# A change to a kernel

A Trainium2 kernel in Tile for eight cores. Each change is traced through the code before it is run; then its result is given, and at the end why.

## The inputs

From the reference program:

~~~python
D_MODEL = 2048
BATCH = 1
SEQ = 256
DEPTH = 2
GRID_W = 64
CTX_LEN = 256
N_MIXERS = 2
N_ATTN_LAYERS = (DEPTH + N_MIXERS - 1) // N_MIXERS
N_FOURIER_LAYERS = DEPTH // N_MIXERS
HEAD_DIM = 64
VALUE_DIM = 2 * HEAD_DIM
N_HEADS = D_MODEL // VALUE_DIM
Q_WIDTH = N_HEADS * 2 * HEAD_DIM
ATTN_WIDTH = N_HEADS * VALUE_DIM
ATTN_SCALE = HEAD_DIM ** -0.5
Q_BLOCK = 128
ROPE_THETA = 10000.0
ROPE_FREQS = HEAD_DIM // 4
FOURIER_GROUPS = 8
FOURIER_WIDTH = D_MODEL
FOURIER_GROUP_DIM = FOURIER_WIDTH // FOURIER_GROUPS
FFN_HIDDEN = ((8 * D_MODEL // 3 + 255) // 256) * 256
RMS_EPS = 1e-6
kernel_name = 'hybrid_diffattn_fnet_dit_trunk'
_drawn_inputs = setup_float32
def setup_float32(seed: int = 0) -> dict:
    key = jax.random.key(0)
    ks = jax.random.split(key, 16)
    nrm = jax.random.normal
    D = D_MODEL
    return {
        'x': nrm(ks[0], (BATCH, SEQ, D), jnp.float32),
        'c': nrm(ks[1], (BATCH, D), jnp.float32),
        'ctx': nrm(ks[2], (BATCH, CTX_LEN, D), jnp.float32),
        'c_ctx': nrm(ks[3], (D,), jnp.float32),
        'mod_w': nrm(ks[4], (DEPTH, D, 6 * D), jnp.float32) * (0.5 * D ** -0.5),
        'mod_b': 0.01 * nrm(ks[5], (DEPTH, 6 * D), jnp.float32),
        'norm_g': 1.0 + 0.05 * nrm(ks[6], (DEPTH, 4, D), jnp.float32),
        'ffn_w_gu': nrm(ks[7], (DEPTH, D, 2 * FFN_HIDDEN), jnp.float32) * D ** -0.5,
        'ffn_w_down': nrm(ks[8], (DEPTH, FFN_HIDDEN, D), jnp.float32) * FFN_HIDDEN ** -0.5,
        'attn_w_qkv': nrm(ks[9], (N_ATTN_LAYERS, D, 2 * Q_WIDTH + ATTN_WIDTH), jnp.float32) * D ** -0.5,
        'attn_w_o': nrm(ks[10], (N_ATTN_LAYERS, ATTN_WIDTH, D), jnp.float32) * ATTN_WIDTH ** -0.5,
        'attn_lambda': 0.1 * nrm(ks[11], (N_ATTN_LAYERS, 4, HEAD_DIM), jnp.float32),
        'attn_subln_g': 1.0 + 0.05 * nrm(ks[12], (N_ATTN_LAYERS, VALUE_DIM), jnp.float32),
        'four_w_in': nrm(ks[13], (N_FOURIER_LAYERS, D, FOURIER_WIDTH), jnp.float32) * D ** -0.5,
        'four_w_out': nrm(ks[14], (N_FOURIER_LAYERS, FOURIER_WIDTH, D), jnp.float32) * FOURIER_WIDTH ** -0.5,
    }
def setup_float32(seed=0):
    import zlib
    import numpy as np
    out = dict(_drawn_inputs(seed))
    spreads = {}
    factors = {}
    for name, (base, spread) in spreads.items():
        noise = np.random.default_rng([zlib.crc32(name.encode()), seed]).standard_normal(out[name].shape)
        drawn = base * np.exp(spread * noise) if base else spread * noise
        out[name] = __import__('jax').numpy.asarray(drawn.astype(out[name].dtype))
    for name, factor in factors.items():
        out[name] = (out[name] * factor).astype(out[name].dtype)
    return out
def setup_inputs():
    return {k: jnp.asarray(v).astype(jnp.bfloat16) for k, v in setup_float32(0).items()}
~~~

## The kernel

This version passes the check below. Parts that the changes do not touch are left out, as marked.

~~~python
import math
from contextlib import ExitStack
import numpy as np
import ml_dtypes
from concourse import mybir
import concourse.bass as bass
D = 2048
EPS = 1e-6
GROUPS = [list(range(8))]
def input_shard_spec():
    c = ("core_a", "core_b", "hbm")
    return {
# ... lines 13 to 19 left out
    bf = ml_dtypes.bfloat16
# ... lines 21 to 44 left out
def kernel(tc, ins, outs):
    nc = tc.nc
    bf = mybir.dt.bfloat16
# ... lines 48 to 50 left out
    AX = mybir.AxisListType
# ... lines 52 to 70 left out
    with ExitStack() as es:
        wp = es.enter_context(tc.sbuf_pool(name="w", bufs=7))
        cp = es.enter_context(tc.sbuf_pool(name="c", bufs=1))
        wk = es.enter_context(tc.sbuf_pool(name="wk", bufs=2))
        ap_ = es.enter_context(tc.sbuf_pool(name="act", bufs=1))
        pm = es.enter_context(tc.psum_pool(name="pm", bufs=8))
        es.enter_context(tc.manual_schedule())
        def wtile():
            return wp.tile([128, 16, 256], bf, name="w8", tag="w8")
        inflight = []
        def load(t, src, on=None, eng=None):
# ... lines 82 to 88 left out
        def dyn(src, c, s, lo, n):
            return src.rearrange("(k p) (s c) -> p k s c", p=128, c=c)[:, :, s, bass.ds(pid * (c // 8) + lo, n)]
        def load_k(w, src, on=None, parts=4):
            n = 16 // parts
            return [load(w[:, i * n : i * n + n], src[:, i * n : i * n + n], on if i == 0 else None) for i in range(parts)]
        def warm(n):
            ps = pm.tile([128, 384], f32, name="warm", tag="ps")
            for _ in range(n):
                nc.tensor.matmul(ps[:], lhsT=ident, rhs=cst[:], start=True, stop=True)
        def pe_tr(dst, src):
            nc.tensor.transpose(dst, src, ident)
# ... lines 100 to 112 stand in the diff
            nsent[0] += 1
            inc = cc.remote_dma_broadcast_einops(dst, src, remote_sem=sem, repeat="R p f -> S p R f")
            gate(cc.last_trigger, on)
            cc.wait_inc(sem, inc, acquire=[dst])
        xin = wk.tile([128, 1024], bf, name="xin", tag="k2", bufs=4)
        dummy = cp.tile([1, 2], f32, name="dummy")
        nc.vector.memset(dummy[:], 0.0)
        nc.scalar.activation(dummy[:, 0:1], dummy[:, 1:2], ACT.Square)
        for w, nm, eng, pd in ((0, "x", None, pid), (1, "ctx", nc.scalar, pida)):
            for hf in range(2):
                load(xin[64 * hf + 32 * w : 64 * hf + 32 * w + 32, :],
                     ins[nm][0, bass.ds(pd * 32, 32), 1024 * hf : 1024 * hf + 1024], eng=eng)
        modw = {}
        def load_mod(i, s, on=None, parts=4):
            modw[i, s] = wtile()
            return load_k(modw[i, s], dyn(ins["mod_w"][i], 2048, s, 0, 256), on, parts)
# ... lines 129 to 150 left out
        nc.vector.scalar_tensor_tensor(junk[:, 512:1024], xin[:, 512:1024], 1.0, xin[:, 512:1024], ALU.mult, ALU.mult,
                                       accum_out=ss[:, 1:2])
# ... lines 153 to 179 left out
        xpay = [wk.tile([128, 2, 8, 32], bf, name=f"xpay{w}", tag="k1", bufs=8) for w in range(2)]
# ... lines 181 to 183 left out
        def mod_thunks(i, s):
            ps = pm.tile([128, 2, 2], f32, name="mod_ps", tag="ps")
            w = modw[i, s]
            def mm(q, k):
                nc.tensor.matmul(ps[:, q, :], lhsT=w[:, k, 128 * q : 128 * q + 128], rhs=cT[:, k::16],
                                 start=(k == 0), stop=(k == 15))
            return ps, [lambda q=q, k=k: mm(q, k) for q in range(2) for k in range(16)]
        def mod_mm(i, s):
            ps, th = mod_thunks(i, s)
            for f in th:
                f()
            return ps
        def mod_scale(dst, i, s, gi, j=0, ps=None):
            ps = ps if ps is not None else mod_mm(i, s)
            t = cp.tile([128, 2], f32, name=f"ms{i}{s}{j}")
            nc.vector.scalar_tensor_tensor(t[:], ps[:, :, j], 1.0, b_own(i, s), ALU.add, ALU.add)
            nc.vector.scalar_tensor_tensor(dst, t[:], SQD, g_own(i, gi), ALU.mult, ALU.mult)
            return ps
        def mod_shift(dst, i, s, ps=None):
            ps = ps if ps is not None else mod_mm(i, s)
            return ps, nc.vector.tensor_tensor(dst, ps[:, :, 0], b_own(i, s), ALU.add)
        def mod_gate(i, s, gi, ps=None):
            a = cp.tile([128, 2], f32, name=f"gate{i}{s}")
            ps = ps if ps is not None else mod_mm(i, s)
            t = cp.tile([128, 2], f32, name=f"mg{i}{s}")
            nc.vector.tensor_tensor(t[:], ps[:, :, 0], b_own(i, s), ALU.add)
            nc.vector.scalar_tensor_tensor(a[:], t[:], SQD, g_own(i, gi), ALU.mult, ALU.mult)
            return a
        def weave(main, small, every=1, at=0):
            o, it = [], iter(small)
            for i, f in enumerate(main):
                o.append(f)
                if i >= at and (i - at) % every == 0:
                    g = next(it, None)
                    if g is not None:
                        o.append(g)
            return o + list(it)
        pay0 = cp.tile([128, 8], f32, name="pay0")
        p_sc = mod_scale(pay0[:, 0:2], 0, 1, 0)
        mod_scale(pay0[:, 4:6], 0, 1, 0, j=1, ps=p_sc)
        p_sh, _ = mod_shift(pay0[:, 2:4], 0, 0)
        last0 = nc.vector.tensor_tensor(pay0[:, 6:8], p_sh[:, :, 1], b_own(0, 0), ALU.add)
        wq, wk_, wv = wtile(), wtile(), wtile()
        qkv = ins["attn_w_qkv"][0]
        wqs = dyn(qkv, 2048, 0, 0, 256)
        load(wq[:, 0:4], wqs[:, 0:4], xready)
        load(wq[:, 4:8], wqs[:, 4:8], last0)
        load(wq[:, 8:12], wqs[:, 8:12])
        load(wq[:, 12:16], wqs[:, 12:16])
        rope = ap_.tile([128, 2, 256], f32, name="rope", tag="rv")
        load(rope[:], rope_d[:, :, :])
        dk = load_k(wk_, dyn(qkv, 2048, 1, 0, 256))
        xal = HB[1][:].rearrange("p a r f -> p (a r f)").rearrange("p (r f) -> p r f", r=8)
        xacv = HB[2][:].rearrange("p a r f -> p (a r f)").rearrange("p (r f) -> p r f", r=8)
        hTc = wtile()
        nc.gpsimd.memset(hTc[:, 0, 0:1], 0.0)
        send(xal, xpay[0][:].rearrange("p h j t -> p (h j t)"))
        send(m0, pay0[:])
        send(rmsall[:], rms0[:])
        send(xacv, xpay[1][:].rearrange("p h j t -> p (h j t)"), on=dk[0])
        load_k(wv, dyn(qkv, 2048, 2, 0, 256))
        xown = ap_.tile([128, 2, 256], bf, name="xown")
        for t in range(2):
            load(xown[:, t, :], ins["x"][0, 128 * t : 128 * t + 128, bass.ds(pid * 256, 256)])
        lamt = cp.tile([128, 256], bf, name="lamt")
        load(lamt[:], ins["attn_lambda"].rearrange("a b c -> (a b c)").partition_broadcast(128))
        for s in (4, 3, 2):
# ... lines 251 to 259 stand in the diff
            tiles = []
            for m in range(0, 6, 2):
                w = wtile()
                for j in range(2):
                    mm = m + j
                    n = 128 if mm < 5 else 64
                    for r0_ in (0, 4):
                        load(w[0:n, 8 * j + r0_ : 8 * j + r0_ + 4, :],
# ... lines 268 to 276 stand in the diff
            d = dst[:, c, :].rearrange("p (r t) -> p r t", r=8)
            sc, sh = m0[:, R, col + q : col + q + 1], m0[:, R, col + 2 + q : col + 3 + q]
            if eng == 0:
                nc.vector.tensor_scalar(d, src, sc, sh, ALU.mult, ALU.add)
            else:
                nc.scalar.activation(d, src, ACT.Identity, scale=sc, bias=sh)
        for c in range(16):
            h_chunk(1 if c % 3 == 2 else 0, hTl, xal, c, 0)
        qp = pm.tile([128, 2, 256], f32, name="qp", tag="ps")
        kp = pm.tile([128, 2, 256], f32, name="kp", tag="ps")
# ... lines 287 to 294 left out
        def rope_apply(ps, raw, dst, sc):
# ... lines 296 to 298 left out
            t1 = wk.tile([128, 2, 256], f32, name="t1", tag="k2", bufs=4)
            t2 = wk.tile([128, 2, 256], f32, name="t2", tag="k2", bufs=4)
            nc.vector.scalar_tensor_tensor(t1[:], ps[:], sc, rope[:, 0:1, :].to_broadcast([128, 2, 256]), ALU.mult, ALU.mult)
            nc.vector.tensor_tensor(t2[:], rp[:], rope[:, 1:2, :].to_broadcast([128, 2, 256]), ALU.mult)
            nc.vector.tensor_tensor(dst, t1[:], t2[:], ALU.add)
        kT = ap_.tile([128, 2, 512], bf, name="kT")
        qT = ap_.tile([128, 2, 256], bf, name="qT", tag="qu")
        for k in range(16):
            head_mm(qp, wq, hTl, k)
        rawq = rope_raw(qp, ASCL)
        rmsb = wk.tile([128, 8], bf, name="rmsb")
        nc.vector.tensor_copy(rmsb[:], rmsall[:, :, 0])
        rbp = pm.tile([128, 8, 32], f32, name="rbp", tag="ps")
        for R in range(8):
            nc.tensor.matmul(rbp[:, R, :], lhsT=rmsb[:, R : R + 1].to_broadcast([128, 128]), rhs=ident[:, 0:32],
# ... lines 314 to 322 stand in the diff
                rope_apply(qp, rawq, qT[:], ASCL)
            head_mm(kp, wk_, hTl, k)
        for c in range(16):
            h_chunk(1 if c % 3 == 2 else 0, hTc, xacv, c, 4)
        rawk = rope_raw(kp, 1.0)
        lprod = cp.tile([128, 2, 64], f32, name="lprod")
        lam4 = lamt[:].rearrange("p (a b d) -> p a b d", a=2, b=2)
        nc.vector.tensor_tensor(lprod[:], lam4[:, :, 0, :], lam4[:, :, 1, :], ALU.mult)
        lsum = cp.tile([128, 2], f32, name="lsum")
        nc.vector.reduce_sum(lsum[:], lprod[:], AX.X)
        lexp = cp.tile([128, 2], f32, name="lexp")
# ... lines 334 to 346 left out
        oready = []
# ... lines 348 to 365 left out
                p = wk.tile([128, 512], bf, name=f"p{c}", tag="k1", bufs=8)
# ... lines 367 to 399 left out
        def at_n(T, op, orr):
            on = wk.tile([128, 2, 128], bf, name="on", tag="s5", bufs=12)
# ... lines 402 to 407 left out
        def flat(t):
            return t.rearrange("p a b -> p (a b)")
# ... lines 410 to 430 left out
        nc.scalar.activation(V[:, 2:4, :], vp1[:], ACT.Copy)
        tpo = pm.tile([128, 2, 2, 128], bf, name="tpo", tag="ps")
        for q in range(2):
            for t in range(2):
                pe_tr(tpo[:, q, t, :], xown[:, t, 128 * q : 128 * q + 128])
# ... lines 436 to 451 stand in the diff
        xx = wk.tile([128, 2, 256], bf, name="xx")
        nc.gpsimd.tensor_tensor(xx[:], xb[:], xb[:], ALU.mult)
        def run(mms, hooks=None):
            for i, f in enumerate(mms):
                if hooks and i in hooks:
                    hooks[i]()
                f()
            if hooks and len(mms) in hooks:
                hooks[len(mms)]()
        def proj(parts):
            yp = [pm.tile([128, 128], f32, name="yp", tag="ps") for _ in range(2)]
            n = len(parts)
            def mm(idx, q):
                w, mv = parts[idx]
                nc.tensor.matmul(yp[q][:], lhsT=w[:, 128 * q : 128 * q + 128], rhs=mv, start=(idx == 0), stop=(idx == n - 1))
            return yp, [lambda i=i, q=q: mm(i, q) for i in range(n) for q in range(2)]
        twos = cp.tile([128, 1], bf, name="twos")
# ... lines 469 to 477 stand in the diff
                self.xx1 = wk.tile([128, 2, 256], bf, name="xx")
                self.h = [dict(), dict()]
                self.r1b = wk.tile([128, 1, 256], bf, name="r1b")
                self.sy = wk.tile([128, 2], f32, name="sy")
                self.ry = wk.tile([128, 2], bf, name="ry")
                self.r1 = wk.tile([128, 2], bf, name="r1")
                nc.gpsimd.memset(self.hN[:, :, 129:130], 0.0)
            def small(self, nm):
                return wk.tile([128, 2, 128], bf, name=nm, tag="s5", bufs=12)
# ... lines 487 to 495 stand in the diff
                for j, (sq, v) in enumerate(parts):
                    for q in range(2):
                        nc.tensor.matmul(stp[:, j : j + 1], lhsT=sq[:, q, :], rhs=v, start=(q == 0), stop=(q == 1))
                stb = wk.tile([128, n], f32, name=nm)
                return stp, stb
# ... lines 501 to 513 stand in the diff
                stp, stb = self.sums("st2", [(self.xx[:, :, 128 * T : 128 * T + 128], ones[:, 0:1]),
                                             (d["zz"], ones[:, 0:1]), (d["xz"], twos[:])])
                nc.vector.tensor_copy(stb[:], stp[:])
                send(sta[:, self.idx, T, :, 1:4], stb[:])
            def b1a(self, T):
                d = self.h[T]
                nc.vector.reduce_sum(self.sy[:, T : T + 1], sta[:, self.idx, T, :, 0], AX.X)
                nc.gpsimd.tensor_tensor(self.ry[:, T : T + 1], self.sy[:, T : T + 1], mhalf[:, 0:1], ALU.pow)
            def b1b(self, T):
                d = self.h[T]
                d["ryb"] = wk.tile([128, 1, 128], bf, name="ryb")
                bp = pm.tile([128, 128], f32, name="bp", tag="ps")
                nc.tensor.matmul(bp[:], lhsT=self.ry[:, T : T + 1].to_broadcast([128, 128]), rhs=ident, start=True, stop=True)
                nc.vector.tensor_copy(d["ryb"][:, 0, :], bp[:])
            def b2a(self, a=0, b=2):
                h = slice(a, b)
                S = wk.tile([128, 2, 3], f32, name="S")[:, h]
                nc.vector.reduce_sum(S, sta[:, self.idx, h, :, 1:4].rearrange("p t r s -> p t s r"), AX.X)
                qy = wk.tile([128, 2], f32, name="qy")[:, h]
                nc.vector.reciprocal(qy, self.sy[:, h])
                e = wk.tile([128, 2], f32, name="e")[:, h]
                nc.vector.tensor_tensor(e, self.ry[:, h], S[:, :, 2], ALU.mult)
                nc.vector.tensor_tensor(qy, S[:, :, 1], qy, ALU.mult)
                nc.vector.scalar_tensor_tensor(e, S[:, :, 0], D * EPS, e, ALU.add, ALU.add)
                nc.vector.tensor_tensor(e, e, qy, ALU.add)
                nc.gpsimd.tensor_tensor(self.r1[:, h], e, mhalf[:, h], ALU.pow)
            def b2b(self, a=0, b=2):
                bp = pm.tile([128, 256], f32, name="bp", tag="ps")
                for T in range(a, b):
# ... lines 543 to 548 stand in the diff
                zv = zbuf[:, T].rearrange("p r (q t) -> p (r q) t", q=2)
                t = {}
                CG = [slice(0, 2), slice(2, 4), slice(4, 8), slice(8, 12), slice(12, 16)]
                def mul(g):
                    n = CG[g].stop - CG[g].start
                    t[g] = wk.tile([128, n, 128], bf, name="tt", tag="k1", bufs=8)
# ... lines 555 to 570 stand in the diff
            def late(self, T):
# ... lines 572 to 583 stand in the diff
                return v.rearrange("p (a t) -> p a t", a=2)[:, :, 0:128]
# ... lines 585 to 598 stand in the diff
                nc.vector.scalar_tensor_tensor(a[0:n, :], g[0:n, :], bias[0:n, 0:1], sg[0:n, :], ALU.add, ALU.mult)
# ... lines 600 to 608 stand in the diff
            run([lambda m=m, k=k, s=s: mm(b3[m], m, k, s, 0, 129, k == 0, False)
                 for k in range(16) for m in range(3) for s in range(2)], hooks0)
            n = 0
            for m in range(3):
                run([lambda k=k, s=s: mm(b3[m], m, k, s, 130, 258, False, k == 15)
                     for k in range(16) for s in range(2)], hooks1[m])
                if m > 0:
                    evac(m - 1, b3[m - 1])
                    early[m - 1]()
            evac(2, b3[2])
# ... lines 619 to 625 stand in the diff
            return [(dn[m // 2][0 : MW[m], 8 * (m % 2) + R, :], hall[m][0 : MW[m], R, 128 * T : 128 * T + 128])
                    for m in ms for R in range(8)]
# ... lines 628 to 634 stand in the diff
        y1, mms = proj(wo_parts(1))
        c0 = P1.c(0)
        run(mms, {10: lambda: (P1.s1(0), P1.s1b(0)), 28: lambda: (P1.s2(0), P1.shift_vec())})
        P1.a(1, y1)
        P1.b1a(0)
# ... lines 640 to 699 stand in the diff
        def fin_T(t0, t1, hooks={}):
            up = pm.tile([128, 2, t1 - t0], f32, name="up", tag="ps")
            for k in range(16):
                if k in hooks:
                    hooks[k]()
                for q in range(2):
                    nc.tensor.matmul(up[:, q, :], lhsT=fin[:, k, 128 * q : 128 * q + 128], rhs=P2.hN[:, k, t0:t1],
                                     start=(k == 0 and q == 0), stop=(k == 15 and q == 1), skip_group_check=True)
            return up
        def fin_u(T, up):
            ts = slice(128 * T, 128 * T + 128)
            ur = wk.tile([128, 2, 128], f32, name="ur", tag="k1", bufs=8)
            nc.vector.tensor_tensor(ur[:], up[:, :, 0:128], P2.r1b[:, :, ts].to_broadcast([128, 2, 128]), ALU.mult)
            for q in range(2):
                nc.vector.tensor_scalar(uT[:, q, ts], ur[:, q, :], fbias[:, q : q + 1], None, ALU.add)
        def fin_v(T):
            ts = slice(128 * T, 128 * T + 128)
            vps = [pm.tile([128, 256], f32, name="vps", tag="ps") for _ in range(2)]
            for j in range(2):
                for q in range(2):
                    nc.tensor.matmul(vps[j][:], lhsT=uT[:, q, ts], rhs=dft[:, q, 256 * j : 256 * j + 256],
                                     start=(q == 0), stop=(q == 1))
            nc.scalar.activation(vb[:, T, 0:256], vps[0][:], ACT.Copy)
# ... lines 723 to 744 stand in the diff
            n = 0
            for t in range(2):
                for part, mat in ((0, 0), (1, 2)):
                    for m in range(2):
                        nc.tensor.matmul(fp[:, m, :], lhsT=vb[:, t, 256 * part + 128 * m : 256 * part + 128 * m + 128],
                                         rhs=dft[:, t, 256 * mat + 128 * K : 256 * mat + 128 * K + 128],
                                         start=(n == 0), stop=(n == 7), skip_group_check=True)
                        n += 1
            if K == 0:
                nc.scalar.activation(fT[K][:], fp[:], ACT.Copy)
# ... lines 755 to 770 stand in the diff
        y1, mms = proj(fo_parts(1))
        c0 = P3.c(0)
        run(mms, {10: lambda: (P3.s1(0), P3.s1b(0)), 28: lambda: (P3.s2(0), P3.shift_vec())})
        P3.a(1, y1)
        P3.b1a(0)
# ... lines 776 to 807 stand in the diff
            for j in range(2):
# ... lines 809 to 850 stand in the diff
~~~

## The check

Each version is built for the chip and then run in the instruction-level simulator with its race detector on. The run must end, and the outputs must be finite and agree with the reference within bounds. A version can fail by a data race, a semaphore race, a deadlock, NaN or inf, wrong values, a read of memory that it has not written, or a refusal by the build. The simulator fills memory that was never written with NaN and refuses most reads of bytes that still belong to an earlier tile. Tile gives a tile its slot at its first write; tiles of one tag take their slots in the order in which the code first writes them, while other ready work may be reordered; a deadlock over slots is found when the kernel is built. The race detector takes semaphore waits and drains, with what follows from them, as order. Queue order serves between TensorE's matmuls and transposes, except in the row-tile case below; on another engine it does not order a compute instruction's write after an earlier compute instruction's read, whatever the distance. It also counts as data races, when nothing orders them, two engines on one PSUM bank and 32-partition quadrant, reads included; two matmuls from different row tiles of one tiling mode into one bank and quadrant; and two Pool instructions in which different Q7 cores both read or both write the same 16 partitions, the cores being counted from each operand's start partition. A wait on an engine's compute instruction covers its earlier compute instructions. Most reads of SBUF or PSUM bytes last written under another tensor's name are refused, padding included.

## Change 1, to the kernel above

~~~diff
--- before.py
+++ after.py
@@ -100,13 +100,14 @@
         HB = [ap_.tile([128, 2, 8, 256], bf, name=f"hb{j}") for j in range(3)]
         hall = [HB[m // 2][:, m % 2] for m in range(6)]
         zbuf = ap_.tile([128, 2, 8, 256], bf, name="zbuf")
+        xbuf = ap_.tile([128, 8, 512], bf, name="xbuf")
         sta = cp.tile([128, 4, 2, 8, 4], f32, name="sta")
         mm_ = cp.tile([128, 4, 8, 8], f32, name="mm_")
         m0, m1, m2, m3 = [mm_[:, j] for j in range(4)]
         rmsall = cp.tile([128, 8, 1], f32, name="rmsall")
         cc = es.enter_context(tc.collective(
             replica_groups=GROUPS,
-            shared_outs=[b[:] for b in HB] + [zbuf[:], sta[:], mm_[:], rmsall[:]], sems=50))
+            shared_outs=[b[:] for b in HB] + [zbuf[:], xbuf[:], sta[:], mm_[:], rmsall[:]], sems=56))
         nsent = [0]
         def send(dst, src, on=None):
             sem = cc.sems[nsent[0]]
@@ -251,9 +252,15 @@
             load_mod(0, s)
         wo = wtile()
         load_k(wo, ins["attn_w_o"][0].rearrange("(k p) n -> p k n", p=128))
-        def load_gu(i, lo, n, s, on=None):
-            w = ap_.tile([128, 16, n], bf, name=f"gu{lo}", tag=f"gu{lo}", bufs=2)
-            load_k(w, dyn(ins["ffn_w_gu"][i], 5632, s, lo, n), on, parts=8 if lo == 0 else 4)
+        def load_gu(i, s, on=None):
+            w = ap_.tile([128, 16, 384], bf, name="gu0", tag="gu0", bufs=2)
+            load_k(w, dyn(ins["ffn_w_gu"][i], 5632, s, 0, 384), on, parts=8)
+            return w
+        def load_gu_hi(i, on=None):
+            w = ap_.tile([128, 16, 640], bf, name="gu384", tag="gu384")
+            load_k(w[:, :, 0:320], dyn(ins["ffn_w_gu"][i], 5632, 0, 384, 320), on)
+            load_k(w[:, :, 384:640], dyn(ins["ffn_w_gu"][i], 5632, 1, 384, 256))
+            load_k(w[:, :, 320:384], dyn(ins["ffn_w_gu"][i], 5632, 1, 640, 64), parts=1)
             return w
         def load_dn(i):
             src = ins["ffn_w_down"][i].rearrange("(R h) n -> R h n", R=8)
@@ -268,9 +275,9 @@
                              src[r0_ : r0_ + 4, 128 * mm : 128 * mm + n, :].rearrange("R p n -> p R n"))
                 tiles.append(w)
             return tiles
-        gu0 = [[load_gu(0, 0, 384, s) for s in range(2)], []]
-        gu1 = [[], []]
-        hTl = ap_.tile([128, 16, 256], bf, name="hTl", tag="xT", bufs=2)
+        gu0 = [[load_gu(0, s) for s in range(2)], None]
+        gu1 = [[], None]
+        hTl = wtile()
         def h_chunk(eng, dst, srcv, c, col):
             R, q = c // 2, c % 2
             src = srcv[:, :, 32 * c : 32 * c + 32]
@@ -314,9 +321,9 @@
                              start=True, stop=True)
         rmst = wk.tile([128, 8, 32], bf, name="rmst")
         nc.vector.tensor_copy(rmst[:], rbp[:])
-        xT = ap_.tile([128, 16, 256], bf, name="xT0", tag="xT", bufs=2)
+        gx = ap_.tile([128, 16, 256], bf, name="gx")
         for c in range(16):
-            nc.gpsimd.tensor_tensor(xT[:, c, :].rearrange("p (r t) -> p r t", r=8), xal[:, :, 32 * c : 32 * c + 32],
+            nc.gpsimd.tensor_tensor(gx[:, c, :].rearrange("p (r t) -> p r t", r=8), xal[:, :, 32 * c : 32 * c + 32],
                                     rmst[:], ALU.mult)
         for k in range(16):
             if k == 4:
@@ -436,16 +443,16 @@
         at_a(U[2])
         o0 = at_o(U[0:2])
         at_a(U[3])
+        p4 = mod_mm(0, 4)
+        pay1 = cp.tile([128, 4], f32, name="pay1")
+        mod_scale(pay1[:, 0:2], 0, 4, 2, ps=p4)
+        send(m1[:, :, 0:2], pay1[:, 0:2])
         at_n(0, *o0)
         o1 = at_o(U[2:4])
-        p4 = mod_mm(0, 4)
         p3 = mod_mm(0, 3)
         at_n(1, *o1)
-        load_mod(0, 5, oready[1])
-        pay1 = cp.tile([128, 4], f32, name="pay1")
-        mod_scale(pay1[:, 0:2], 0, 4, 2, ps=p4)
         mod_shift(pay1[:, 2:4], 0, 3, ps=p3)
-        send(m1[:, :, 0:4], pay1[:])
+        send(m1[:, :, 2:4], pay1[:, 2:4])
         A1 = mod_gate(0, 2, 1)
         xb = wk.tile([128, 2, 256], bf, name="xb")
         nc.vector.tensor_copy(xb[:], tpo[:].rearrange("p q t j -> p q (t j)"))
@@ -469,9 +476,10 @@
         nc.vector.memset(twos[:], 2.0)
         W = {1: 6, 3: 6}
         class Passage:
-            def __init__(self, idx, A, xb, xx, xT, mall):
-                self.idx, self.A, self.xb, self.xx, self.xT, self.mall = idx, A, xb, xx, xT, mall
-                self.x1 = ap_.tile([128, 16, 256], bf, name=f"x1_{idx}", tag="xT", bufs=2)
+            def __init__(self, idx, A, sc, xb, xx, mall):
+                self.idx, self.A, self.xb, self.xx, self.mall = idx, A, xb, xx, mall
+                self.AG = wk.tile([128, 2], f32, name="AG")
+                nc.vector.tensor_tensor(self.AG[:], A[:], sc, ALU.mult)
                 self.hN = ap_.tile([128, 16, 260], bf, name=f"h_{idx}", tag="hN", bufs=1)
                 self.hc = [slice(0, 128), slice(130, 258)]
                 self.xb1 = wk.tile([128, 2, 256], bf, name="xb")
@@ -487,9 +495,12 @@
             def a(self, T, yp):
                 d = self.h[T]
                 d["z"], d["sq"] = self.small("z"), self.small("sq")
+                d["zg"] = self.small("zg")
                 for q in range(2):
                     nc.scalar.activation(d["sq"][:, q, :], yp[q][:], ACT.Square)
-                    self.zi = nc.vector.tensor_scalar(d["z"][:, 1 - q, :], yp[1 - q][:], self.A[:, 1 - q : 2 - q], None, ALU.mult)
+                    self.zi = nc.vector.tensor_scalar(d["zg"][:, 1 - q, :], yp[1 - q][:], self.AG[:, 1 - q : 2 - q], None, ALU.mult)
+                for q in range(2):
+                    nc.scalar.activation(d["z"][:, q, :], yp[q][:], ACT.Copy, scale=self.A[:, q : q + 1])
             def sums(self, nm, parts):
                 n = len(parts)
                 stp = pm.tile([128, 3], f32, name="stp", tag="ps")
@@ -501,13 +512,13 @@
             def s1(self, T):
                 d = self.h[T]
                 stp, stb = self.sums("st1", [(d["sq"], ones[:, 0:1])])
-                nc.vector.tensor_scalar(stb[:], stp[:, 0:1], D * EPS / 8, None, ALU.add)
+                self.st1 = nc.vector.tensor_scalar(stb[:], stp[:, 0:1], D * EPS / 8, None, ALU.add)
                 send(sta[:, self.idx, T, :, 0:1], stb[:])
-                send(zbuf[:, T], flat(d["z"][:]))
+                send(zbuf[:, T], flat(d["zg"][:]))
             def s1b(self, T):
                 d = self.h[T]
                 d["zz"], d["xz"] = self.small("zz"), self.small("xz")
-                nc.vector.tensor_tensor(d["zz"][:], d["z"][:], d["z"][:], ALU.mult)
+                nc.scalar.activation(d["zz"][:], d["z"][:], ACT.Square)
                 nc.vector.tensor_tensor(d["xz"][:], d["z"][:], self.xb[:, :, 128 * T : 128 * T + 128], ALU.mult)
             def s2(self, T):
                 d = self.h[T]
@@ -543,6 +554,12 @@
                     nc.tensor.matmul(bp[:, 128 * T : 128 * T + 128], lhsT=self.r1[:, T : T + 1].to_broadcast([128, 128]),
                                      rhs=ident, start=True, stop=True)
                 nc.vector.tensor_copy(self.r1b[:, 0, 128 * a : 128 * b], bp[:, 128 * a : 128 * b])
+            def base(self, src, c):
+                sc = self.mall[:, c // 2, c % 2 : c % 2 + 1]
+                if c % 2 == 0:
+                    nc.vector.tensor_scalar(gx[:, c, :], src(c), sc, None, ALU.mult)
+                else:
+                    nc.scalar.activation(gx[:, c, :], src(c), ACT.Copy, scale=sc)
             def c(self, T):
                 ts = slice(128 * T, 128 * T + 128)
                 hc = self.hc[T]
@@ -555,16 +572,8 @@
                     nc.vector.tensor_tensor(t[g][:], zv[:, CG[g], :],
                                             self.h[T]["ryb"][:].to_broadcast([128, n, 128]), ALU.mult)
                 def add(g):
-                    nc.vector.tensor_tensor(self.x1[:, CG[g], ts], self.xT[:, CG[g], ts], t[g][:], ALU.add)
-                def gain(g):
-                    for c in range(CG[g].start, CG[g].stop):
-                        sc = self.mall[:, c // 2, c % 2 : c % 2 + 1]
-                        if c in (0, 2, 4, 8, 12):
-                            nc.vector.tensor_scalar(self.hN[:, c, hc], self.x1[:, c, ts], sc, None, ALU.mult)
-                        else:
-                            nc.scalar.activation(self.hN[:, c, hc], self.x1[:, c, ts], ACT.Copy, scale=sc)
-                order = [(mul, 0), (mul, 1), (add, 0), (gain, 0), (add, 1), (mul, 2), (gain, 1), (add, 2), (mul, 3),
-                         (gain, 2), (add, 3), (mul, 4), (gain, 3), (add, 4), (gain, 4)]
+                    nc.vector.tensor_tensor(self.hN[:, CG[g], hc], gx[:, CG[g], ts], t[g][:], ALU.add)
+                order = [(mul, 0), (mul, 1), (add, 0), (add, 1), (mul, 2), (mul, 3), (add, 2), (mul, 4), (add, 3), (add, 4)]
                 return [lambda f=f, g=g: f(g) for f, g in order]
             def shift_vec(self):
                 nc.vector.tensor_copy(self.hN[:, :, 128].rearrange("p (r q) -> p r q", q=2), self.mall[:, :, 2:4])
@@ -572,12 +581,21 @@
                 ts = slice(128 * T, 128 * T + 128)
                 d = self.h[T]
                 t = self.small("zr")
-                nc.vector.tensor_tensor(t[:], d["z"][:], d["ryb"][:].to_broadcast([128, 2, 128]), ALU.mult)
-                nc.vector.tensor_tensor(self.xb1[:, :, ts], self.xb[:, :, ts], t[:], ALU.add)
-                nc.vector.tensor_tensor(self.xx1[:, :, ts], self.xb1[:, :, ts], self.xb1[:, :, ts], ALU.mult)
+                nc.gpsimd.tensor_tensor(t[:], d["z"][:], d["ryb"][:].to_broadcast([128, 2, 128]), ALU.mult)
+                nc.gpsimd.tensor_tensor(self.xb1[:, :, ts], self.xb[:, :, ts], t[:], ALU.add)
+            def late_xx(self):
+                nc.scalar.activation(self.xx1[:], self.xb1[:], ACT.Square)
+            def late_send(self):
+                for q in range(2):
+                    send(xbuf[:, :, 256 * q : 256 * q + 256], self.xb1[:, q, :])
+        def xsrc(c):
+            return xbuf[:, c // 2, 256 * (c % 2) : 256 * (c % 2) + 256]
+        def gsrc(c):
+            return gx[:, c, :]
         MW = [128, 128, 128, 128, 128, 64]
         def gate_up(P, gu, hooks0, hooks1, early, extra, after):
             hN = P.hN
+            glo, ghi = gu
             def two(v):
                 return v.rearrange("p (a t) -> p a t", a=2)
             def gtok(v):
@@ -585,14 +603,15 @@
             def evac(m, ps):
                 n = MW[m]
                 bias = wk.tile([128, 3], f32, name="bias", tag="bias", bufs=4)
-                for s in range(2):
-                    nc.vector.tensor_copy(bias[0:n, s : s + 1], ps[s][0:n, 128:129])
+                pg, pu = (ps[0][0:n], ps[1][0:n]) if m < 5 else (ps[0][0:64], ps[0][64:128])
+                nc.vector.tensor_copy(bias[0:n, 0:1], pg[:, 128:129])
+                nc.vector.tensor_copy(bias[0:n, 1:2], pu[:, 128:129])
                 nc.vector.tensor_scalar(bias[0:n, 2:3], bias[0:n, 0:1], 0.5, None, ALU.mult)
                 g, u = [wk.tile([128, 256], f32, name="gq", tag="k1", bufs=8) for _ in range(2)]
-                nc.vector.tensor_tensor(two(g[0:n]), gtok(ps[0][0:n]), two(P.r1b[0:n, 0, :]), ALU.mult)
+                nc.vector.tensor_tensor(two(g[0:n]), gtok(pg), two(P.r1b[0:n, 0, :]), ALU.mult)
                 sg = wk.tile([128, 256], bf, name="sg", tag="k1", bufs=8)
                 nc.scalar.activation(sg[0:n, :], g[0:n, :], ACT.Tanh, scale=0.5, bias=bias[0:n, 2:3])
-                nc.vector.tensor_tensor(two(u[0:n]), gtok(ps[1][0:n]), two(P.r1b[0:n, 0, :]), ALU.mult)
+                nc.vector.tensor_tensor(two(u[0:n]), gtok(pu), two(P.r1b[128 - n : 128, 0, :]), ALU.mult)
                 hid = ap_.tile([128, 256], bf, name="hid", tag="hid", bufs=3)
                 nc.vector.tensor_scalar(sg[0:n, :], sg[0:n, :], 0.5, 0.5, ALU.mult, ALU.add)
                 a = wk.tile([128, 256], f32, name="ga", tag="k1", bufs=8)
@@ -600,9 +619,13 @@
                 P.hi = nc.vector.scalar_tensor_tensor(hid[0:n, :], u[0:n, :], bias[0:n, 1:2], a[0:n, :], ALU.add, ALU.mult)
                 send(hall[m][0:n], hid[0:n, :])
             def mm(ps, m, k, s, t0, t1, first, last):
-                n, off = MW[m], 128 * (m % 3)
-                nc.tensor.matmul(ps[s][0:n, t0:t1], lhsT=gu[m // 3][s][:, k, off : off + n], rhs=hN[:, k, t0:t1],
-                                 start=first, stop=last, skip_group_check=True)
+                if m < 3:
+                    w = glo[s][:, k, 128 * m : 128 * m + 128]
+                elif m < 5:
+                    w = ghi[:, k, 384 * s + 128 * (m - 3) : 384 * s + 128 * (m - 3) + 128]
+                else:
+                    w = ghi[:, k, 256:384]
+                nc.tensor.matmul(ps[s][:, t0:t1], lhsT=w, rhs=hN[:, k, t0:t1], start=first, stop=last, skip_group_check=True)
             def banks():
                 return [pm.tile([128, 260], f32, name="gp", tag="ps") for _ in range(2)]
             b3 = [banks() for _ in range(3)]
@@ -619,7 +642,7 @@
             for m in range(3, 6):
                 ps = banks()
                 run(weave([lambda k=k, s=s: mm(ps, m, k, s, 0, 258, k == 0, k == 15)
-                           for k in range(16) for s in range(2)], extra[m - 3]))
+                           for k in range(16) for s in range(2 if m < 5 else 1)], extra[m - 3]))
                 evac(m, ps)
                 after[m - 3]()
         def dn_parts(dn, T, ms=range(6)):
@@ -628,7 +651,9 @@
         nop = lambda: None
         def wo_parts(T):
             return [(wo[:, 2 * R + h, :], HB[0][:, T, R, 128 * h : 128 * h + 128]) for R in range(8) for h in range(2)]
-        P1 = Passage(1, A1, xb, xx, xT, m1)
+        P1 = Passage(1, A1, pay1[:, 0:2], xb, xx, m1)
+        for c in range(16):
+            P1.base(gsrc, c)
         y0, mms = proj(wo_parts(0))
         run(mms)
         P1.a(0, y0)
@@ -640,60 +665,67 @@
         warm(2)
         P1.b1b(0)
         P1.s1(1)
-        gu0[1] = [load_gu(0, 384, 320, s, (P1.zi, None)[s]) for s in range(2)]
+        gu0[1] = load_gu_hi(0, P1.st1)
         dn0 = load_dn(0)
+        load_mod(1, 1)
+        load_mod(0, 5)
+        load_mod(1, 0)
         fin = wtile()
         load_k(fin, ins["four_w_in"][0].rearrange("(k p) n -> p k n", p=128))
         dft = ap_.tile([128, 2, 768], bf, name="dft")
         load(dft[:], dft_d[:, :, :])
-        load_mod(1, 1)
         warm(W[1])
-        run(c0[:10])
+        run(c0[:7])
         P1.b1a(1)
         P1.s1b(1)
-        run(c0[10:])
+        run(c0[7:])
         def h1a():
             P1.b1b(1)
             run(P1.c(1))
-            P1.b2a()
-        def h1b():
             P1.late(0)
             P1.late(1)
+            P1.b2a()
         pay2 = cp.tile([128, 4], f32, name="pay2")
-        A2p, A2t = mod_thunks(0, 5)
-        A2 = []
-        gate_up(P1, gu0, {14: lambda: P1.s2(1), 44: h1a}, [None, {31: P1.b2b}, {31: h1b}],
-                [nop, lambda: load_mod(1, 0, P1.hi)], [[], A2t, []],
-                [nop, lambda: (A2.append(mod_gate(0, 5, 3, A2p)), load_mod(1, 2, P1.hi)), nop])
-        A2 = A2[0]
-        gu1[0].append(load_gu(1, 0, 384, 0, P1.hi))
-        P2 = Passage(2, A2, P1.xb1, P1.xx1, P1.x1, m2)
+        nothing = [[], [], []]
+        gate_up(P1, gu0, {14: lambda: P1.s2(1), 32: h1a}, [None, {31: P1.b2b}, None],
+                [P1.late_send, nop], nothing, [P1.late_xx, nop, nop])
         y0, mm0 = proj(dn_parts(dn0, 0))
         y1, mm1 = proj(dn_parts(dn0, 1))
         scp, sct = mod_thunks(1, 1)
-        shp, sht = mod_thunks(1, 0)
-        run(weave(mm0[:64] + mm1[:32], sct + sht, at=24))
+        run(weave(mm0[:64], sct, at=16))
         mod_scale(pay2[:, 0:2], 1, 1, 0, ps=scp)
-        mod_shift(pay2[:, 2:4], 1, 0, ps=shp)
-        send(m2[:, :, 0:4], pay2[:])
+        send(m2[:, :, 0:2], pay2[:, 0:2])
+        A2p, A2t = mod_thunks(0, 5)
+        run(weave(mm1[:32], A2t))
+        A2 = mod_gate(0, 5, 3, A2p)
+        P2 = Passage(2, A2, pay2[:, 0:2], P1.xb1, P1.xx1, m2)
+        load_mod(1, 2)
+        load_mod(1, 4)
+        gu1[0].append(load_gu(1, 0))
         run(mm0[64:])
         P2.a(0, y0)
+        for c in range(16):
+            P2.base(xsrc, c)
+        shp, sht = mod_thunks(1, 0)
         c0 = P2.c(0)
         def p2a():
             P2.b1b(0)
-            run(c0[:7])
-        run(mm1[32:],
-            {11: lambda: (P2.s1(0), P2.s1b(0), gu1[0].append(load_gu(1, 0, 384, 1, P2.zi))), 28: lambda: (P2.s2(0), P2.shift_vec(), P2.b1a(0)),
-             50: p2a})
+            run(c0[:4])
+        def p2s():
+            mod_shift(pay2[:, 2:4], 1, 0, ps=shp)
+            send(m2[:, :, 2:4], pay2[:, 2:4])
+        run(weave(mm1[32:], sht, at=16),
+            {11: lambda: (P2.s1(0), P2.s1b(0)), 28: lambda: (P2.s2(0), P2.b1a(0)), 86: p2s, 90: p2a})
         P2.a(1, y1)
         P2.s1(1)
-        run(c0[7:10])
+        run(c0[4:7])
         P2.s1b(1)
-        run(c0[10:])
+        P2.shift_vec()
+        run(c0[7:])
         fout = wtile()
-        load_k(fout, ins["four_w_out"][0].rearrange("(k p) n -> p k n", p=128), P2.zi)
-        load_mod(1, 4)
+        load_k(fout, ins["four_w_out"][0].rearrange("(k p) n -> p k n", p=128), P2.st1)
         load_mod(1, 3)
+        gu1[0].append(load_gu(1, 1))
         uT = ap_.tile([128, 2, 256], bf, name="uT", tag="qu")
         vb = ap_.tile([128, 2, 512], bf, name="vb", tag="rv")
         fbias = cp.tile([128, 2], f32, name="fbias")
@@ -723,22 +755,29 @@
             nc.vector.tensor_copy(vb[:, T, 256:512], vps[1][:])
         c1 = P2.c(1)
         P2.b1a(1)
-        up0 = fin_T(0, 129, {4: lambda: P2.s2(1), 8: lambda: P2.b2a(0, 1)})
+        up0 = fin_T(0, 129, {8: lambda: P2.s2(1), 10: lambda: P2.b2a(0, 1)})
+        P2.late(0)
         P2.b1b(1)
-        run(c1[:7])
+        run(c1[:4])
         B1p, B1t = mod_thunks(1, 2)
         run(B1t)
         P2.b2b(0, 1)
         nc.vector.tensor_copy(fbias[:], up0[:, :, 128])
-        run(c1[7:12])
+        run(c1[4:7])
         P2.b2a(1, 2)
-        run(c1[12:])
+        run(c1[7:])
+        P2.late(1)
         fin_u(0, up0)
         up1 = fin_T(130, 258, {14: lambda: P2.b2b(1, 2)})
+        P2.late_xx()
+        P2.late_send()
         fin_v(0)
         fin_u(1, up1)
         fin_v(1)
         B1 = mod_gate(1, 2, 1, B1p)
+        pay3 = cp.tile([128, 4], f32, name="pay3")
+        mod_scale(pay3[:, 0:2], 1, 4, 2)
+        send(m3[:, :, 0:2], pay3[:, 0:2])
         fT = [ap_.tile([128, 2, 128], bf, name=f"fT{t}", tag=f"of{t}") for t in range(2)]
         for K in range(2):
             fp = pm.tile([128, 2, 128], f32, name="fp", tag="ps")
@@ -755,16 +794,14 @@
             else:
                 fready = nc.vector.tensor_copy(fT[K][:], fp[:])
             send(HB[0][:, K], flat(fT[K][:]))
-        gu1[1].append(load_gu(1, 384, 320, 0, fready))
-        P2.late(0)
-        P2.late(1)
-        pay3 = cp.tile([128, 4], f32, name="pay3")
-        mod_scale(pay3[:, 0:2], 1, 4, 2)
+        gu1[1] = load_gu_hi(1, fready)
+        P3 = Passage(3, B1, pay3[:, 0:2], P2.xb1, P2.xx1, m3)
+        for c in range(16):
+            P3.base(xsrc, c)
         mod_shift(pay3[:, 2:4], 1, 3)
-        send(m3[:, :, 0:4], pay3[:])
+        send(m3[:, :, 2:4], pay3[:, 2:4])
         def fo_parts(T):
             return [(fout[:, 2 * R + m, :], HB[0][:, T, R, 128 * m : 128 * m + 128]) for R in range(8) for m in range(2)]
-        P3 = Passage(3, B1, P2.xb1, P2.xx1, P2.x1, m3)
         y0, mms = proj(fo_parts(0))
         run(mms)
         P3.a(0, y0)
@@ -776,32 +813,35 @@
         warm(2)
         P3.b1b(0)
         P3.s1(1)
-        gu1[1].append(load_gu(1, 384, 320, 1, P3.zi))
         load_mod(1, 5)
         dn1 = load_dn(1)
         warm(W[3])
-        run(c0[:10])
+        run(c0[:7])
         P3.b1a(1)
         P3.s1b(1)
-        run(c0[10:])
+        run(c0[7:])
         def h3a():
             P3.b1b(1)
             run(P3.c(1))
+            P3.late(0)
+            P3.late(1)
             P3.b2a()
         B2p, B2t = mod_thunks(1, 5)
         b2h = cp.tile([128, 2, 2], bf, name="b2h")
         def b2_vec(B2):
             nc.vector.tensor_copy(b2h[:, 0, :], B2[:])
             nc.vector.tensor_tensor(b2h[:, 1, :], B2[:], b2h[:, 0, :], ALU.subtract)
-        xnat = wtile()[:].rearrange("p a b -> p (a b)").rearrange("p (t n) -> p t n", t=2)
-        def nat(t):
-            for c0 in (0, 8):
-                tq = pm.tile([128, 8, 128], bf, name="tq", tag="ps")
-                for c in range(8):
-                    pe_tr(tq[:, c, :], P3.x1[:, c0 + c, 128 * t : 128 * t + 128])
-                nc.vector.tensor_copy(xnat[:, t, 128 * c0 : 128 * c0 + 1024], flat(tq[:]))
-        gate_up(P3, gu1, {14: lambda: P3.s2(1), 44: h3a}, [None, {31: P3.b2b}, None], [nop, nop], [[], B2t, []],
-                [lambda: nat(0), lambda: (nat(1), b2_vec(mod_gate(1, 5, 3, B2p))), nop])
+        def nat():
+            tq = pm.tile([128, 2, 2, 128], bf, name="tq", tag="ps")
+            for t in range(2):
+                for q in range(2):
+                    pe_tr(tq[:, t, q, :], P3.xb1[:, q, 128 * t : 128 * t + 128])
+            xo = wk.tile([128, 2, 256], bf, name="xo", tag="k1", bufs=8)
+            nc.vector.tensor_copy(xo[:], tq[:].rearrange("p t q j -> p t (q j)"))
+            for t in range(2):
+                send(xbuf[:, :, 256 * t : 256 * t + 256], xo[:, t, :])
+        gate_up(P3, gu1, {14: lambda: P3.s2(1), 32: h3a}, [None, {31: P3.b2b}, None], [nop, nop], [[], B2t, []],
+                [nat, lambda: b2_vec(mod_gate(1, 5, 3, B2p)), nop])
         gb = wk.tile([128, 256], f32, name="gb", tag="k1", bufs=8)
         gp = pm.tile([128, 256], f32, name="gbp", tag="ps")
         for q in range(2):
@@ -809,42 +849,47 @@
                 nc.tensor.matmul(gp[:, 128 * q : 128 * q + 128], lhsT=b2h[:, j, q : q + 1].to_broadcast([128, 128]),
                                  rhs=ident, start=(j == 0), stop=(j == 1))
         nc.vector.tensor_copy(gb[:], gp[:])
-        yl = [pm.tile([128, 256], f32, name="yl", tag="ps") for _ in range(2)]
-        def last_mm(T, ms):
-            for m in ms:
-                for R, (w, hd) in enumerate(dn_parts(dn1, T, [m])):
-                    nc.tensor.matmul(yl[T][:], lhsT=hd, rhs=w, start=(m == 0 and R == 0), stop=(m == 5 and R == 7),
-                                     skip_group_check=True)
-        def last_y(T):
-            sq = wk.tile([128, 256], bf, name="sql", tag="s5", bufs=12)
-            ssl = wk.tile([128, 1], f32, name="ssl")
-            nc.scalar.activation(sq[:], yl[T][:], ACT.Square, accum_out=ssl[:])
-            zn = wk.tile([128, 256], bf, name="zn", tag="s5", bufs=12)
-            nc.vector.tensor_tensor(zn[:], yl[T][:], gb[:], ALU.mult)
-            send(sta[:, 0, T, :, 0:1], ssl[:])
-            send(zbuf[:, T], zn[:])
+        yl = [[pm.tile([128, 128], f32, name="yl", tag="ps") for q in range(2)] for T in range(2)]
+        def last_mm(T, ms, qs=(0, 1)):
+            for q in qs:
+                for m in ms:
+                    for R, (w, hd) in enumerate(dn_parts(dn1, T, [m])):
+                        nc.tensor.matmul(yl[T][q][:], lhsT=hd, rhs=w[:, 128 * q : 128 * q + 128], start=(m == 0 and R == 0),
+                                         stop=(m == 5 and R == 7), skip_group_check=True)
+        lss = [wk.tile([128, 2], f32, name="lss") for T in range(2)]
+        def last_y(T, q):
+            sq = wk.tile([128, 128], bf, name="sql", tag="s5", bufs=12)
+            nc.scalar.activation(sq[:], yl[T][q][:], ACT.Square, accum_out=lss[T][:, q : q + 1])
+            zn = wk.tile([128, 128], bf, name="zn", tag="s5", bufs=12)
+            nc.vector.tensor_tensor(zn[:], yl[T][q][:], gb[:, 128 * q : 128 * q + 128], ALU.mult)
+            if q == 1:
+                send(sta[:, 0, T, :, 0:2], lss[T][:])
+            send(zbuf[:, T, :, 128 * q : 128 * q + 128], zn[:])
         def last_out(T):
             S = wk.tile([128, 1], f32, name="Sf")
-            nc.vector.reduce_sum(S[:], sta[:, 0, T, :, 0], AX.X)
+            nc.vector.reduce_sum(S[:], sta[:, 0, T, :, 0:2], AX.XY)
             nc.vector.tensor_scalar(S[:], S[:], D * EPS, None, ALU.add)
             ry = wk.tile([128, 1], f32, name="ryf")
             nc.gpsimd.tensor_tensor(ry[:], S[:], mhalf[:, 0:1], ALU.pow)
-            for hf in range(2):
-                ob = wk.tile([128, 1024], bf, name="ob", tag="k2", bufs=4)
-                zv = flat(zbuf[:, T, 4 * hf : 4 * hf + 4, :])
-                xv = xnat[:, T, 1024 * hf : 1024 * hf + 1024]
-                if hf == 0:
-                    nc.vector.scalar_tensor_tensor(ob[:], zv, ry[:], xv, ALU.mult, ALU.add)
-                else:
-                    tm = wk.tile([128, 1024], bf, name="tm", tag="k2", bufs=4)
-                    nc.scalar.activation(tm[:], zv, ACT.Copy, scale=ry[:])
-                    nc.vector.tensor_tensor(ob[:], tm[:], xv, ALU.add)
-                nc.sync.dma_start(out=out[0, 128 * T : 128 * T + 128, 1024 * hf : 1024 * hf + 1024], in_=ob[:])
+            zt = zbuf[:, T]
+            for q in range(2):
+                zq = zt[:, :, 128 * q : 128 * q + 128]
+                nc.vector.tensor_scalar(zq, zq, ry[:], None, ALU.mult)
+            for g in range(4):
+                ob = wk.tile([128, 2, 256], bf, name="ob", tag="k1", bufs=8)
+                eng = nc.gpsimd if g == 3 else nc.vector
+                eng.tensor_tensor(ob[:], zt[:, 2 * g : 2 * g + 2, :], xbuf[:, 2 * g : 2 * g + 2, 256 * T : 256 * T + 256],
+                                  ALU.add)
+                (nc.sync, nc.scalar)[g % 2].dma_start(out=out[0, 128 * T : 128 * T + 128, 512 * g : 512 * g + 512],
+                                                      in_=flat(ob[:]))
         last_mm(0, range(4))
         last_mm(1, range(2))
         last_mm(0, range(4, 6))
-        last_y(0)
-        last_mm(1, range(2, 6))
+        last_y(0, 0)
+        last_y(0, 1)
+        last_mm(1, range(2, 6), (0,))
+        last_y(1, 0)
         last_out(0)
-        last_y(1)
+        last_mm(1, range(2, 6), (1,))
+        last_y(1, 1)
         last_out(1)
~~~

### Trace

1. The diff in order.
 - Buffers: new `xbuf` [128,8,512] bf16 joins `shared_outs`; `sems` goes 50 to 56.
 - `load_gu` now serves only the low 384 columns. `load_gu_hi` packs 640 columns in tag `gu384`, whose bufs fall from 2 to the pool's 1.
 - `hTl` leaves tag `xT` (bufs=2) and becomes `wtile()`, tag `w8`. `xT` becomes `gx`, one buffer.
 - The `m1` payload is sent in halves, and `load_mod(0, 5)` moves later.
 - `Passage`: `AG`, `zg`, `base`, `add` straight into `hN`, `late` on Pool, `late_xx`, `late_send`.
 - `evac`/`mm`: m=5 puts gate and up into one bank, partitions 0:64 and 64:128.
 - Schedule around P1, P2, P3: base loops, load order, split `m2` and `m3` sends, hooks 44 to 32.
 - Tail: `nat` sends `xbuf`; `yl` is four [128,128] tiles; `last_out` scales `zbuf` in place and writes `ob` from tag `k1`.

2. `gu384` columns. 0:320 holds gate 384..703, 320:384 holds up 640..703, 384:640 holds up 384..639. `mm` at m=3, s=1 reads 384:512 and at m=4 reads 512:640, which are up 384..511 and 512..639. At m=5 it reads 256:384, that is gate 640..703 then up 640..703. The columns agree.

3. `evac` at m=5, n=64. `pu = ps[0][64:128]` is paired with `P.r1b[128 - n : 128, 0, :]`, so both inputs start at partition 64 and the output starts at 0. Only one tensor input is in PSUM, as the Trainium skill requires of VectorE. `ps[1]` is neither written nor read at m=5. The operands are legal.

4. Could a remote write to `xbuf` overtake a peer's `base` reads? The second write sends P2's `xb1`, which needs `ryb` for T=1, so `sta` from every core. A peer's `P2.s1(1)` sends after `st1` on VectorE, behind its even bases, and `st1` reads sums of `sq`, which ACT wrote after its odd bases. The peer's reads are therefore finished before its `sta` leaves. The third write, in `nat`, depends on P3's sums in the same way.

5. Values. `AG` is A times the core's own scale, `gx` is x times that scale, and `add` forms their normalised sum, which matches the removed `gain`. P1's base runs in place through `gsrc`; its scale `m1[..., 0:2]` is sent before. P2's shift: the 32 `sht` thunks start after main index 16 and finish near index 80, while `p2s` sits at 86, so `shp` is complete.

6. Slots of `w8`, since `hTl` joined the tag. The pool is `wp = ... bufs=7`, and no hunk alters it. First writes in code order, from the printed lines:
 - the weights of `modw[0, 1]` and `modw[0, 0]`, whose loads stand in left-out lines and which are read by the `pay0` matmuls;
 - `wq`, then `wk_`;
 - `hTc`, by `nc.gpsimd.memset(hTc[:, 0, 0:1], 0.0)`;
 - `wv`, by `load_k(wv, ...)`;
 - `modw[0, 4]`, `modw[0, 3]`, `modw[0, 2]`, by the loop `for s in (4, 3, 2)`;
 - `wo`, by `load_k(wo, ...)`;
 - `hTl`, by the first `h_chunk(..., hTl, xal, c, 0)`.

7. Running this with seven slots. After `pay0` the two earliest modulation tiles are dead. The live set before `wo` is `wq`, `wk_`, `hTc`, `wv`, `modw[0,4]`, `modw[0,3]`, `modw[0,2]`: exactly seven. `wo` is the eighth and needs one to be released. Extra `w8` tiles in left-out lines could not enlarge the free count.

8. Which of the seven can be released before `hTl` is written?
 - `wq` is last read in `head_mm(qp, wq, hTl, k)`, whose moving operand is `hTl`.
 - `wk_` is read in `head_mm(kp, wk_, hTl, k)`, the same.
 - `hTc` is still to be filled by `h_chunk(..., hTc, xacv, c, 4)`, after the `kp` loop, and then read.
 - `wv` forms the values; those reads are in left-out lines, and the values are of `hTl` and `hTc`. The printed `V[:, 2:4, :]` copy stands just before the `tpo` transposes, long after.
 - `modw[0,4]`, `modw[0,3]` and `modw[0,2]` are read by `mod_mm(0, 4)`, `mod_mm(0, 3)` and `mod_gate(0, 2, 1)`, all on the far side of attention.
 So every release lies behind the first write of `hTl`.

9. Does anything let `hTl` take a slot ahead of `wo`? `load_k(wo, ...)` stands before `hTl = wtile()` and its first `h_chunk`, and tiles of one tag are first written in code order. Even granting that `wo` could wait for its slot while VectorE proceeds, no slot would be free for `hTl`, since the seven are held. The cycle is: `wo` waits for a release such as `wq`'s; `wq`'s last matmul waits for `hTl`; `hTl` waits for a slot behind `wo`. Previously `hTl` came from tag `xT`, so `wo` merely waited until `qp` was done.

10. Is the space otherwise in reach? `xbuf` and `gx` add 8 KiB each; tag `xT` gives back 16 KiB and `gu384` stays at 20 KiB (20480 bytes against two of 10240). There is no large growth to refuse on.

11. Remaining places, briefly. `s5` holds twelve: `oj` and `on` twice each, then five per T, then `zr`, reusing released slots. At the tail, `gb` keeps one `k1` slot, and the eighth `ob` returns to it after `last_y(1, 1)`. `yl` takes four banks. In `last_out` the in-place `zq` scaling follows the received `zbuf`. No second fault is seen there.

12. The slot cycle comes first: it depends on no timing, arises before attention, and is met when the kernel is built. The forecast is a deadlock over the `w8` slots among `wo`, `wq` and `hTl`.

Verdict before the run: it deadlocks (chance of passing: 5 in 100).

### Result

The version deadlocked.

~~~text
concourse.bass_interp.DeadlockException: Deadlock detected!
Tile w8_319 (needed by I-320, InstDMACopy from kernel.py::82) is waiting for a slot of tag 'w8' (without tag= or offset=, a tile's tag is its name) of pool 'w' (bufs=7); all of that tag's slots are held by w8_272, w8_273, w8_274, w8_285, w8_304, w8_309, w8_314.
If the tiles on a line above must be live at the same time, raise bufs= for their tag or give some of them another tag.
Core 0, ins I-321, InstDMACopy from kernel.py::82 deadlocked waiting for instruction I-320, InstDMACopy from kernel.py::82 to start in instruction I-321
Core 0, ins I-322, InstDMACopy from kernel.py::82 deadlocked waiting for instruction I-321, InstDMACopy from kernel.py::82 to start in instruction I-322
Core 0, ins I-328, InstDMACopy from kernel.py::82 deadlocked waiting for instruction I-323, InstDMACopy from kernels/tile_own_570ca24966f
~~~

## Trying a fix

Steps 6 to 9 found it: `w8_319`, needed by I-320, is `wo`; its seven holders are the live set of step 7, `bufs=7`. The printed message does not name `hTl`, which needs storage outside `w8`: the `hN` slot is idle until `P1`.

~~~diff
--- before.py
+++ after.py
@@ -278,5 +278,5 @@
         gu0 = [[load_gu(0, s) for s in range(2)], None]
         gu1 = [[], None]
-        hTl = wtile()
+        hTl = ap_.tile([128, 16, 256], bf, name="hTl", tag="hN", bufs=1)
         def h_chunk(eng, dst, srcv, c, col):
             R, q = c // 2, c % 2
~~~

`hTl` no longer queues behind `wo`, so the `qp` matmuls can finish and release `wq` for it. Its 8192 bytes fit the existing 8320-byte `hN` slot, so space does not grow. `P1` must wait for the last `hTl` read, likely in the left-out value projection, before its memset of `hN`. A recount of later `w8` loads finds no second cycle; the main risk is a race in the untested sends or Pool work. Chance of passing: 77 in 100.

The patched version passed the check.

The run confirms that moving `hTl` to the idle `hN` slot cures the cycle; the patched version was not run on a chip. The cause's "needs storage outside `w8`" is too strong: by the order rule, a first write of `hTl` ahead of one of the seven holders', such as `modw[0, 2]`'s, should also do, since the load that then lacks a slot can take that of `wq`. Ahead of `wo`'s alone it would not do, since all seven slots are already held there. Given up is `hTl`'s place in `w8`: `P1`'s memset of `hN` now waits for it. The last read of `hTl` was a guess at left-out lines.

## Why change 1 failed

The rule that decides is the check's, as given: tiles of one tag are first written in the order in which the code writes them. A claim that finds all seven slots held is therefore harmless only if some holder's release needs neither the claimed tile nor a tile of that tag first written after it. Before the change the same seven were held, but `hTl` had tag `xT`, so `qp` finished and freed `wq`.

On a chip. The build stops while the instructions are being ordered, so no program exists and nothing reaches a chip.

The trace in hindsight. The forecast of a deadlock was right, and for the real cause. Steps 6 to 9 decided it. Step 8 is wrong in one detail: `mod_mm(0, 4)` and `mod_mm(0, 3)` are not on the far side of attention, since the first stands before `at_n(0, *o0)` and the second before `at_n(1, *o1)`; both still come after the `hTl` matmuls, so its conclusion holds. The recounts hold: 20480 bytes against two of 10240, `sht` ending at index 79 before hook 86, ten `small` tiles plus two `on` and two `oj`. Step 6 took the `modw[0, 1]` and `modw[0, 0]` loads from left-out lines, and step 8 the reads of `wv` and the body of `head_mm`. Step 9's question, whether `hTl` could take a slot ahead of `wo`, is settled as it answered. Steps 3, 4 and 11 concern code that the patched version keeps, and the check raised nothing there.

To carry over. When a change moves a tile into a shared tag, list that tag's first writes in code order and ask, at each one that finds all `bufs` slots held, whether some holder can be released without that tile or a tile of that tag first written later. Here a slot of another tag, idle until `P1`, broke the cycle.
